# Hybrid transformer step: FFN, convolution, forgetting attention, memory attention, FFN

A Trainium2 kernel in raw Bass, and a series of changes to it. Each change is traced through the code, then its result is given.

The kernel keeps the activations transposed in `xT` and passes them through an FFN, a convolution mixer, a fox attention loop, a memory attention loop and a second FFN. PE computes every projection as three float32r products of high and low halves (`split3`). ScalarE does the activations and many copies, VectorE the normalisations and the `resid` additions, Pool many of the high/low splits, and the sync engine the loads and stores. All matmul output goes through the eight 512-column banks of `PS`, which successive phases share. Order between engines comes only from counted semaphores such as `proj`, `nrm`, `expd`, `orow`, `odone` and `resid`, whose thresholds grow with the iteration number.

## The inputs

The reference program's inputs, by name, type and shape:

~~~text
x_prompt: float32 [1, 1024, 1024]
x_sample: float32 [1, 32, 1024]
cache_fox_k: float32 [1, 1, 128, 8, 64]
cache_fox_v: float32 [1, 1, 128, 8, 64]
cache_fox_logf: float32 [1, 1, 128, 8]
state_conv: float32 [1, 1, 2, 256]
cache_mem_k: float32 [1, 1, 256, 4, 64]
cache_mem_v: float32 [1, 1, 256, 4, 64]
mem_prompt: float32 [1, 256, 1024]
norm_ffn1: float32 [1, 1024]
w_ffn1_gate: float32 [1, 1024, 2816]
w_ffn1_up: float32 [1, 1024, 2816]
w_ffn1_down: float32 [1, 2816, 1024]
norm_mix: float32 [1, 1024]
w_in: float32 [1, 1024, 2568]
b_forget: float32 [1, 8]
conv_w: float32 [1, 3, 256]
conv_b: float32 [1, 256]
q_norm_fox: float32 [1, 64]
k_norm_fox: float32 [1, 64]
q_norm_mem: float32 [1, 64]
k_norm_mem: float32 [1, 64]
norm_mem: float32 [1, 1024]
w_mem_kv: float32 [1, 1024, 512]
w_out: float32 [1, 1024, 1024]
norm_ffn2: float32 [1, 1024]
w_ffn2_gate: float32 [1, 1024, 2816]
w_ffn2_up: float32 [1, 1024, 2816]
w_ffn2_down: float32 [1, 2816, 1024]
norm_final: float32 [1, 1024]
~~~

## The kernel

This version passes the check below. Parts that the changes do not touch are left out, as marked.

~~~python
import concourse.bass as bass
import concourse.mybir as mybir
from concourse.alu_op_type import AluOpType as ALU
from contextlib import ExitStack, nullcontext
F32 = mybir.dt.float32
F32R = mybir.dt.float32r
BF16 = mybir.dt.bfloat16
ACT = mybir.ActivationFunctionType
AX = mybir.AxisListType
P = 128
EPS = 1e-6
MASKED = -1e30
EXP_LN_SET = "natural_log_exp_and_others"
SILU_SET = "silu_and_others"
def hybrid_step(nc, i, o):
    D = i["x_prompt"].shape[2]
    SEQ = i["x_prompt"].shape[1]
    DEC = i["x_sample"].shape[1]
    PAST = i["cache_fox_k"].shape[2]
    NMEM = i["mem_prompt"].shape[1]
    DFF = i["w_ffn1_gate"].shape[2]
    HD = i["q_norm_fox"].shape[1]
    CONV = i["state_conv"].shape[3]
    FH = i["b_forget"].shape[1]
    FOX = FH * HD
    MEM = i["w_mem_kv"].shape[2] // 2
    T = SEQ + DEC
    KT = D // P
    PAIR = P // HD
    CHUNKS = [(0, 384), (384, 384), (768, T - 768)]
    CN = 384
    TILES = [(t * P, min(P, T - t * P)) for t in range((T + P - 1) // P)]
    NT = len(TILES)
    PT = SEQ // P
    NF = DFF // (2 * P)
    KEYS = SEQ + PAST + DEC
# ... lines 37 to 40 left out
    SCALE = float(HD) ** -0.5
    ctx = ExitStack()
    with ctx:
        def sb(name, shape, dt=F32, scope=ctx):
            return scope.enter_context(nc.sbuf_tensor(name, shape, dt))
        def sem(name):
            return ctx.enter_context(nc.semaphore(name))
        PS = ctx.enter_context(nc.psum_tensor("banks", [P, 8 * 512], F32))
        def bank(b, n, rows=P):
            return PS[0:rows, 512 * b:512 * b + n]
        xT = sb("xT", [P, KT, T])
# ... lines 52 to 85 left out
        hf = sb("h_f32", [P, 4, CN], F32, fs)
        fs.close()
        ms_ = ExitStack()
        mixh = sb("mix_hi", [P, T], F32R, ms_)
        mixl = sb("mix_lo", [P, T], F32R, ms_)
        mixf = sb("mix_f32", [P, T], F32, ms_)
        qz = sb("qT_by_head", [P, PAIR, T], F32, ms_)
        qT = qz[:, 0, :]
        vT = sb("vT", [P, T], F32, ms_)
        hsq = sb("head_squares", [P, 2, CN], F32, ms_)
        hr0 = sb("head_r0", [P, 2, CN], F32, ms_)
        hr = sb("head_rstd", [P, CN], F32, ms_)
        cs = ExitStack()
        cin = sb("conv_in", [P, T + 4], F32, cs)
# ... lines 100 to 106 left out
        FL = sb("logf_rows", [FH, KEYS], F32, cs)
        FC = sb("F_rows", [FH, KEYS], F32, cs)
        FN = sb("minusF_rows", [FH, KEYS], F32, cs)
# ... lines 110 to 125 left out
            vtok=sb("mv_by_token", [P, 2, P], F32, es), ck=sb("cache_mk", [P, 2, P], F32, es),
            cv=sb("cache_mv", [P, 2, P], F32, es), prob=sb("mprobs", [P, 2, NMEM], F32, es),
            pT=sb("mprobsT", [P, 2, NMEM], F32, es), osb=sb("mo_by_token", [P, 2, P], F32, es),
            m=sb("mrow_max", [P, 20], F32, es), b=sb("mrow_bias", [P, 20], F32, es),
            s=sb("mrow_sum", [P, 20], F32, es), r=sb("mrow_rsum", [P, 20], F32, es))
        memtok = sb("mem_by_token", [P, 2, D], F32, es)
        memsq = PS[:, 0:D]
        memf = [b[:, 0:4 * NMEM].rearrange("p (k n) -> p k n", k=4) for b in (mixf, vT)]
        memh = sb("memT_hi", [P, KT, NMEM], F32R, es)
        meml = sb("memT_lo", [P, KT, NMEM], F32R, es)
        es.close()
        ms_.close()
        negF_rows = nc.dram_tensor("negF_rows", (FH, KEYS), F32, kind="Internal").ap()
# ... lines 139 to 142 left out
        def semaphores(tag, names):
            return {n: sem(f"{tag}_{n}") for n in names.split()}
        x0 = semaphores("x0", "loaded0 loaded1 loaded2 turned copied_lo copied_hi")
        FFN = [semaphores(f"ffn{n}", "loaded_a loaded_b dloaded hi_a hi_b lo_a lo_b dhi dlo gate_done up_done silu_done "
                    "act_made act_hi act_lo down_done resid") for n in (1, 2)]
        NORM = [semaphores(f"norm{n}", "squares sums mean rough dve hi lo") for n in (1, 2, 3)]
        fg = semaphores("forget", "wloaded wsplit proj dve act past turned copied stored")
        LOOPS = {k: semaphores(k, "wloaded oloaded w_hi w_lo o_hi o_lo proj odone resid mix stored" + more)
                 for k, more in (("conv", " state_loaded act dve"), ("fox", " dve"), ("mem", ""))}
        ATT = {k: semaphores(k + "_att", "cloaded squares sums rough nrm vcopied tturned tcopied scores smax expd pturned "
# ... lines 153 to 156 left out
        ITER = {"conv": CONV // P, "fox": FOX // P, "mem": MEM // P}
        ORDER = ["conv", "fox", "mem"]
        ROW0 = {"conv": 0, "fox": CONV, "mem": CONV + FOX}
        WG = [i["w_ffn1_gate"][0], i["w_ffn2_gate"][0]]
        WU = [i["w_ffn1_up"][0], i["w_ffn2_up"][0]]
        WD = [i["w_ffn1_down"][0], i["w_ffn2_down"][0]]
# ... lines 163 to 165 left out
        def cols(w, start, n=P):
            return w.rearrange("(k p) n -> p k n", p=P)[:, :, bass.ds(start, n)]
        def repeated(eng, n):
            return nullcontext(0) if n == 1 else eng.Fori(0, n)
        wait_regs = {}
        def wait_apart(eng, sem_, value):
            if not isinstance(value, int):
                r = wait_regs.get(str(eng.engine)) or eng.alloc_register(f"wait_{eng.engine}")
                wait_regs[str(eng.engine)] = r
                eng.reg_add(r, value - 1, 1)
                value = r
            eng.wait_ge(s_const, 12)
            eng.wait_ge(sem_, value)
        def split3(eng, out, w_hi, w_lo, x_hi, x_lo, first, last):
            eng.matmul(out, w_hi, x_hi, start=first, stop=False)
            eng.matmul(out, w_hi, x_lo, start=False, stop=False)
            return eng.matmul(out, w_lo, x_hi, start=False, stop=last)
        block = ctx.enter_context(nc.Block())
        NA = 2 * NT
        UNITS = [(a // 2, a % 2) for a in range(NA)]
        FOXU = [(t, j, TILES[t][1], (t + 1) * P if t < PT else PAST + DEC) for t, j in UNITS]
        MEMU = [(t, j, TILES[t][1], NMEM) for t, j in UNITS]
        KIND = {"fox": FOXU, "mem": MEMU}
        def kblocks(kind, a):
            W = KIND[kind][a][3]
            return [(c, min(P, W - c)) for c in range(0, W, P)]
        def groups(kind, a):
            k = kblocks(kind, a)
            return [k[g:g + 4] for g in range(0, len(k), 4)]
        def turn_order(kind):
            seq = [("p", 0, g) for g in range(len(groups(kind, 0)))]
            for a in range(NA):
                if a + 1 < NA:
                    seq += [("p", a + 1, g) for g in range(len(groups(kind, a + 1)))]
                if a % 2 == 0 and a >= 2:
                    seq.append(("o", a // 2 - 1, 0))
            seq.append(("o", NT - 1, 0))
            return {x: n for n, x in enumerate(seq)}
        TURN = {k: turn_order(k) for k in ("fox", "mem")}
        NTURN = {k: len(TURN[k]) for k in TURN}
        PROJ = {"fox": [("k", 0, c) for c in range(3)] + [("q", 1, c) for c in range(3)] +
                       [("v", 2, c) for c in range(3)],
                "mem": [("q", 0, c) for c in range(3)] + [("k", 1, 0), ("v", 2, 0)]}
        PBANK = {"fox": [0, 1, 2, 3, 4, 5, 0, 1, 2], "mem": [0, 1, 2, 3, 4]}
        NORMED = {k: [n for n, u in enumerate(PROJ[k]) if u[0] != "v"] for k in PROJ}
        NV = {k: sum(u[0] == "v" for u in PROJ[k]) for k in PROJ}
        def span(kind, n):
            what, _, c = PROJ[kind][n]
            return (0, NMEM) if kind == "mem" and what != "q" else CHUNKS[c]
        def pieces(kind, n):
            what, _, c = PROJ[kind][n]
            s, w = span(kind, n)
            if what == "q":
                return [("q0", s, 0, w), ("q1", s, 0, w)]
            if kind == "mem" or s + w <= SEQ:
                return [("k", s, 0, w)]
            return [("k", s, 0, SEQ - s), ("k", SEQ + PAST, SEQ - s, DEC)]
        def nrm_count(kind, m):
            return sum(3 + len(pieces(kind, n)) for n in NORMED[kind][:m + 1])
        NRM = {k: nrm_count(k, len(NORMED[k]) - 1) for k in PROJ}
        TT = {"fox": [("k", 0, 4), ("k", 4, 4), ("k", 8, 1), ("c", 0, 1), ("v", 0, 4), ("v", 4, 4), ("v", 8, 1)],
              "mem": [("k", 0, 2), ("c", 0, 2), ("v", 0, 2)]}
        NTT = {k: len(TT[k]) for k in TT}
        TTV = {k: [n for n, g in enumerate(TT[k]) if g[0] == "v"] for k in TT}
        def tile_rows(kind, t):
            return TILES[t][1] if kind == "fox" else P
        def tok_source(kind, what, t):
            n = tile_rows(kind, t)
            if what == "v":
                return vT[:, t * P:t * P + n]
            kT = (fx if kind == "fox" else mm_)["kT"]
            at = t * P if kind == "mem" or t < PT else SEQ + PAST
            return kT[:, at:at + n]
        BUF = {"fox": fx, "mem": mm_}
        CPIECES = [(0, 384, 0, 0), (384, 384, 0, 1), (768, SEQ - 768, 0, 2), (SEQ, DEC, 2, 2)]
        CBANK = [3, 4, 5, 6, 7, 0, 1, 2, 3]
        MBANK = [4, 0, 4]
        OBANK = {"conv": 4, "fox": 0, "mem": 0}
        def rsum_step(a):
            return 2 * a if a else 1
        def ocopy_step(a):
            return 2 * a + 3 if a < NA - 1 else 2 * NA
        @block.sync
        def _(sp):
            def load_x(c):
                for t in range(3 * c, 3 * c + 3):
                    s, n = TILES[t]
                    src = xp[s:s + n, :] if t < PT else xsm[:, :]
                    sp.dma_start(xtok[0:n, t, :], src).then_inc(x0[f"loaded{c}"], 16)
            load_x(0)
            load_x(1)
# ... lines 257 to 267 left out
            def load_gu(n, g, j):
                f = FFN[n]
                for half, w in enumerate((WG[n], WU[n])):
                    sp.dma_start(raw[:, 2 * j + half, :].rearrange("p (k n) -> p k n", k=KT),
                                 cols(w, g * 2 * P + j * P)).then_inc((f["loaded_a"], f["loaded_b"])[j], 16)
            def load_down(n, g):
                for j in range(2):
                    sp.dma_start(rawd[:, j, :], WD[n][bass.ds(g * 2 * P + j * P, P), :]).then_inc(FFN[n]["dloaded"], 16)
# ... lines 276 to 289 left out
            def load_mixer(kind, it):
                L = LOOPS[kind]
                src = {"conv": [(w_in, U0), (w_in, C0), (w_in, B0)], "fox": [(w_in, K0), (w_in, Q0), (w_in, V0)],
                       "mem": [(w_in, QM0), (w_kv, 0), (w_kv, MEM)]}[kind]
                for b, (w, c) in enumerate(src):
                    sp.dma_start(raw[:, b, :].rearrange("p (k n) -> p k n", k=KT), cols(w, it * P + c))\
                      .then_inc(L["wloaded"], 16)
            def load_out(kind, it):
                sp.dma_start(raw[:, 3, :], w_out[bass.ds(it * P + ROW0[kind], P), :]).then_inc(LOOPS[kind]["oloaded"], 16)
# ... lines 299 to 306 left out
            def step_ahead(kind, it):
                L = LOOPS[kind]
                sp.wait_ge(L["w_lo"], 3 * it + 3)
                load_mixer(kind, it + 1)
            def out_ahead(kind, it):
                sp.wait_ge(LOOPS[kind]["o_lo"], it + 1)
                load_out(kind, it + 1)
            def next_loop(kind):
                prev = ORDER[ORDER.index(kind) - 1]
                n = ITER[prev]
                sp.wait_ge(LOOPS[prev]["w_lo"], 3 * n)
                load_mixer(kind, 0)
                sp.wait_ge(LOOPS[prev]["o_lo"], n)
                load_out(kind, 0)
            L = LOOPS["conv"]
# ... lines 322 to 352 left out
            def attention_io(kind, it, more):
                L, A, B = LOOPS[kind], ATT[kind], BUF[kind]
# ... lines 355 to 407 left out
        def _(pool):
# ... lines 409 to 436 left out
            def gu_lo(n, g, j):
                f = FFN[n]
                pool.wait_ge((f["hi_a"], f["hi_b"])[j], g + 1)
                pool.tensor_tensor(wlo[:, 2 * j:2 * j + 2, :], raw[:, 2 * j:2 * j + 2, :],
                                   whi[:, 2 * j:2 * j + 2, :].bitcast(F32), ALU.subtract)\
                    .then_inc((f["lo_a"], f["lo_b"])[j], 1)
# ... lines 443 to 455 left out
            def ffn(n):
                with repeated(pool, NF - 1) as g:
                    ffn_group(n, g, True)
                ffn_group(n, NF - 1, False)
# ... lines 460 to 464 left out
            def w_lo(L, it, b):
                pool.tensor_tensor(wlo[:, b, :], raw[:, b, :], whi[:, b, :].bitcast(F32), ALU.subtract)\
                    .then_inc(L["w_lo"], 1)
            def o_lo(L):
                pool.tensor_tensor(wlo[:, 3, :], raw[:, 3, :], whi[:, 3, :].bitcast(F32), ALU.subtract)\
                    .then_inc(L["o_lo"], 1)
            def conv_lo(it):
                L = LOOPS["conv"]
                for b in range(3):
                    pool.wait_ge(L["w_hi"], 3 * it + b + 1)
                    w_lo(L, it, b)
                pool.wait_ge(L["o_hi"], it + 1)
                o_lo(L)
            def split_in(kind, it, before):
                L = LOOPS[kind]
                before()
                wait_apart(pool, L["wloaded"], 48 * it + 48)
                for b in range(3):
                    pool.tensor_copy(whi[:, b, :], raw[:, b, :]).then_inc(L["w_hi"], 1)
                    pool.wait_ge(L["w_hi"], 3 * it + b + 1)
                    w_lo(L, it, b)
            def split_out(kind, it, before):
                L = LOOPS[kind]
                before()
                wait_apart(pool, L["oloaded"], 16 * it + 16)
                pool.tensor_copy(whi[:, 3, :], raw[:, 3, :]).then_inc(L["o_hi"], 1)
                pool.wait_ge(L["o_hi"], it + 1)
                o_lo(L)
# ... lines 493 to 506 left out
            def used(kind, it):
                n = 9 if kind == "conv" else len(PROJ[kind])
                return lambda: pool.wait_ge(LOOPS[kind]["proj"], n * it + n)
            def out_used(kind, it):
                return lambda: pool.wait_ge(LOOPS[kind]["odone"], 24 * it + 24)
            def mix_split_conv(it):
                L = LOOPS["conv"]
                for p in range(4):
                    s, w = CPIECES[p][0:2]
                    pool.wait_ge(L["act"], 12 * it + 3 * p + 3)
                    pool.tensor_tensor(mixl[:, s:s + w], mixf[:, s:s + w], mixh[:, s:s + w].bitcast(F32),
                                       ALU.subtract).then_inc(L["mix"], 1)
            def mix_split(kind, it):
                L = LOOPS[kind]
                for t in range(NT):
                    s, w = TILES[t]
                    wait_apart(pool, ATT[kind]["pcopied"], NTURN[kind] * it + TURN[kind]["o", t, 0] + 1)
                    pool.tensor_copy(mixh[:, s:s + w], mixf[:, s:s + w]).then_inc(L["mix"], 1)
                    pool.wait_ge(L["mix"], 2 * NT * it + 2 * t + 1)
                    pool.tensor_tensor(mixl[:, s:s + w], mixf[:, s:s + w], mixh[:, s:s + w].bitcast(F32),
                                       ALU.subtract).then_inc(L["mix"], 1)
            for it in range(ITER["conv"]):
                last = it + 1 == ITER["conv"]
                mix_split_conv(it)
                if last:
                    split_in("fox", 0, used("conv", it))
                    split_out("fox", 0, out_used("conv", it))
                else:
                    conv_lo(it + 1)
            with repeated(pool, ITER["fox"] - 1) as it:
                split_in("fox", it + 1, used("fox", it))
                mix_split("fox", it)
                split_out("fox", it + 1, out_used("fox", it))
            split_in("mem", 0, used("fox", ITER["fox"] - 1))
            mix_split("fox", ITER["fox"] - 1)
            split_out("mem", 0, out_used("fox", ITER["fox"] - 1))
# ... lines 543 to 560 left out
        def _(act):
            def x_copy(t):
                s, n = TILES[t]
                act.wait_ge(x0["turned"], 2 * t + 1)
                act.activation(xT[:, 0:4, s:s + n],
                               bank(2 * (t % 2), 512).rearrange("p (k n) -> p k n", k=4)[:, :, 0:n],
                               ACT.Copy).then_inc(x0["copied_lo"], 1)
            def norm_squares(n, c, ready):
                s, w = CHUNKS[c]
                ready(c)
                if c:
                    act.wait_ge(NORM[n]["sums"], 3 * c)
                act.activation(nsq[:, :, 0:w], xT[:, :, s:s + w], ACT.Square).then_inc(NORM[n]["squares"], 1)
            def rough(sem_, at, ms, r0):
                act.activation(r0, ms, ACT.Ln, bias=epsc[0:ms.shape[0], 0:1]).then_inc(sem_, 1)
                act.wait_ge(sem_, at + 1)
                act.activation(r0, r0, ACT.Exp, scale=-0.5).then_inc(sem_, 1)
            def norm_rest(n, c):
                N = NORM[n]
# ... lines 580 to 587 left out
            def norm(n, ready):
                norm_squares(n, 0, ready)
                norm_squares(n, 1, ready)
                norm_rest(n, 0)
                norm_squares(n, 2, ready)
                norm_rest(n, 1)
                norm_rest(n, 2)
            def gu_hi(n, g, j):
                f = FFN[n]
                act.wait_ge((f["loaded_a"], f["loaded_b"])[j], 32 * g + 32)
                act.activation(whi[:, 2 * j:2 * j + 2, :], raw[:, 2 * j:2 * j + 2, :], ACT.Copy)\
                    .then_inc((f["hi_a"], f["hi_b"])[j], 1)
# ... lines 600 to 614 left out
            def ffn(n):
                nc.scalar.preload_act_table_set(SILU_SET)
                with repeated(act, NF - 1) as g:
                    ffn_group(n, g, True)
                ffn_group(n, NF - 1, False)
            nc.scalar.preload_act_table_set(EXP_LN_SET)
            act.wait_ge(s_const, 12)
            def x_ready(c):
                act.wait_ge(x0["copied_lo"], 3 * c + 3)
                act.wait_ge(x0["copied_hi"], 3 * c + 3)
# ... lines 625 to 640 left out
            def conv_hi(it):
                L = LOOPS["conv"]
# ... lines 643 to 652 left out
            def conv_step(it):
                L = LOOPS["conv"]
# ... lines 655 to 673 left out
            def pair_step(kind, it):
                A, B, L = ATT[kind], BUF[kind], LOOPS[kind]
                NP, NM = len(PROJ[kind]), len(NORMED[kind])
# ... lines 677 to 690 left out
                for q, (what, t0, nt) in enumerate(TT[kind]):
# ... lines 692 to 694 left out
                    if what == "c":
                        at = SEQ if kind == "fox" else NMEM
                        act.activation(B["kT"][:, at:at + nt * P], src, ACT.Copy).then_inc(A["tcopied"], 1)
                    else:
                        dst = B["ktok" if what == "k" else "vtok"]
# ... lines 700 to 712 left out
                def turned(key):
# ... lines 714 to 716 left out
                    if key[0] == "o":
                        s, w = TILES[key[1]]
                        act.activation(mixf[:, s:s + w], PS[:, b:b + w], ACT.Copy).then_inc(A["pcopied"], 1)
                        return
                    a = key[1]
# ... lines 722 to 751 left out
            def head_rough(kind, it, m):
                A = ATT[kind]
                w = span(kind, NORMED[kind][m])[1]
                n = len(NORMED[kind]) * it + m
                act.wait_ge(A["sums"], n + 1)
                rough(A["rough"], 2 * n, bank(6 + m % 2, w), hr0[:, m % 2, 0:w])
            with repeated(act, ITER["fox"]) as it:
                pair_step("fox", it)
            act.wait_ge(mp["loaded"], 16)
            act.wait_ge(LOOPS["fox"]["resid"], 24 * ITER["fox"] + 4)
            for t in range(2):
                if t:
                    act.wait_ge(mp["act"], t)
                act.activation(memsq, memtok[:, t, :], ACT.Square, accum_out=tiny[:, t:t + 1])\
                    .then_inc(mp["act"], 1)
            act.wait_ge(mp["dve"], 1)
# ... lines 768 to 773 left out
            gu_hi(1, 0, 1)
            norm(2, lambda c: act.wait_ge(LOOPS["mem"]["resid"], 24 * (ITER["mem"] - 1) + 8 * (c + 1) + 4))
            ffn(1)
            nc.scalar.preload_act_table_set(EXP_LN_SET)
# ... lines 778 to 788 left out
        def _(dve):
# ... lines 790 to 794 left out
            def x_copy(t):
                s, n = TILES[t]
                dve.wait_ge(x0["turned"], 2 * t + 2)
                dve.tensor_copy(xT[:, 4:8, s:s + n],
                                bank(1 + 2 * (t % 2), 512).rearrange("p (k n) -> p k n", k=4)[:, :, 0:n])\
                   .then_inc(x0["copied_hi"], 1)
            def rstd(sem_, at, ms, r0, r):
                dve.scalar_tensor_tensor(r, ms, EPS, r0, ALU.add, ALU.mult).then_inc(sem_, 1)
                dve.wait_ge(sem_, at + 1)
                dve.scalar_tensor_tensor(r, r, -0.5, r0, ALU.mult, ALU.mult).then_inc(sem_, 1)
                dve.wait_ge(sem_, at + 2)
                dve.scalar_tensor_tensor(r, r, 1.5, r0, ALU.add, ALU.mult).then_inc(sem_, 1)
                dve.wait_ge(sem_, at + 3)
            def norm_chunk(n, c):
                N = NORM[n]
# ... lines 810 to 814 left out
                def lo(k):
                    dve.wait_ge(N["hi"], KT * c + k + 1)
                    dve.tensor_tensor(hl[:, k, s:s + w], hf[:, k % 4, 0:w], hh[:, k, s:s + w].bitcast(F32),
                                      ALU.subtract).then_inc(N["lo"], 1)
                for k in range(KT):
                    if KT * c + k >= 4:
                        dve.wait_ge(N["lo"], KT * c + k - 3)
                    dve.scalar_tensor_tensor(hf[:, k % 4, 0:w], xT[:, k, s:s + w], gain[:, n, k:k + 1],
                                             nr[:, 0:w], ALU.mult, ALU.mult).then_inc(N["dve"], 1)
                    if k >= 2:
                        lo(k - 2)
# ... lines 826 to 856 left out
            def conv_step(it):
                L = LOOPS["conv"]
                for p, (s, w, sh, c) in enumerate(CPIECES):
                    col = s - CHUNKS[c][0]
                    base = 16 * it + 4 * p
                    def proj(which):
                        b = 512 * CBANK[3 * c + which] + col
                        return PS[:, b:b + w]
# ... lines 865 to 875 left out
                    for tap in range(2):
                        dve.wait_ge(L["dve"], base + 1 + tap)
                        dve.scalar_tensor_tensor(cacc[:, s:s + w], cin[:, s + sh + tap:s + sh + tap + w],
                                                 cvw[:, tap, it:it + 1], cacc[:, s:s + w], ALU.mult, ALU.add)\
                           .then_inc(L["dve"], 1)
                    dve.wait_ge(L["dve"], base + 3)
                    dve.tensor_tensor(mixf[:, s:s + w], cacc[:, s:s + w], proj(2), ALU.mult).then_inc(L["dve"], 1)
            def resid(kind, it):
                L = LOOPS[kind]
                for m in range(24):
                    c, d = divmod(m, KT)
                    s, w = CHUNKS[c]
                    dve.wait_ge(L["odone"], 24 * it + m + 1)
                    dve.tensor_tensor(xT[:, d, s:s + w], xT[:, d, s:s + w], bank(OBANK[kind] + m % 4, w), ALU.add)\
                       .then_inc(L["resid"], 1)
            for it in range(ITER["conv"]):
                conv_step(it)
# ... lines 893 to 902 left out
                if it == 0:
                    for c, (s, w) in enumerate(CHUNKS):
                        dve.wait_ge(fg["proj"], c + 1)
                        dve.tensor_scalar(fz[:, s:s + w], bank(c, w, FH), bfor[:, 0:1], None, ALU.add).then_inc(fg["dve"], 1)
                    dve.wait_ge(fg["dve"], 3)
                    dve.scalar_tensor_tensor(fe[:, :], fz[:, :], -1.0, fz[:, :], ALU.mult, ALU.max).then_inc(fg["dve"], 1)
                    dve.wait_ge(fg["past"], 1)
                    dve.tensor_copy(FL[:, SEQ:SEQ + PAST], bank(3, PAST, FH)).then_inc(fg["dve"], 1)
            dve.wait_ge(fg["dve"], 9)
            dve.tensor_scalar(FN[:, :], FC[:, :], -1.0, None, ALU.mult).then_inc(fg["dve"], 1)
            for n, (dst, b) in enumerate(((ltok, 0), (Ftok, 1))):
                dve.wait_ge(fg["turned"], n + 1)
                dve.tensor_copy(dst[:, 0:PT, :], bank(b, PT * FH).rearrange("p (t h) -> p t h", h=FH))\
                   .then_inc(fg["copied"], 1)
                dve.tensor_copy(dst[0:DEC, PT, :], PS[0:DEC, 512 * b + PT * FH:512 * b + NT * FH])\
                   .then_inc(fg["copied"], 1)
            def pair_step(kind, it):
                A, B, L = ATT[kind], BUF[kind], LOOPS[kind]
                NM = len(NORMED[kind])
                dst = {"q0": qz[:, 0, :], "q1": qz[:, 1, :], "k": B["kT"]}
                part = {"q0": slice(0, HD), "q1": slice(HD, P), "k": slice(0, P)}
                g = {"q": hgain[:, 4:5] if kind == "fox" else hgain[:, 5:6],
                     "k": hgain[:, 1:2] if kind == "fox" else hgain[:, 3:4]}
                for m, n in enumerate(NORMED[kind]):
                    w = span(kind, n)[1]
                    at = NRM[kind] * it + nrm_count(kind, m - 1)
                    dve.wait_ge(A["rough"], 2 * (NM * it + m) + 2)
                    if m:
                        dve.wait_ge(A["nrm"], at)
                    rstd(A["nrm"], at, bank(6 + m % 2, w), hr0[:, m % 2, 0:w], hr[:, 0:w])
                    for what, c0, b0, pn in pieces(kind, n):
                        b = 512 * PBANK[kind][n] + b0
                        r = part[what]
                        dve.scalar_tensor_tensor(dst[what][r, c0:c0 + pn], PS[r, b:b + pn], g[what[0]][r],
                                                 hr[r, b0:b0 + pn], ALU.mult, ALU.mult).then_inc(A["nrm"], 1)
                if kind == "fox":
                    dve.tensor_copy(Fp[:, 0:PT, :], Ftok[:, 0:PT, bass.ds(it * PAIR, PAIR)]).then_inc(L["dve"], 1)
                    dve.tensor_copy(Fp[0:DEC, PT, :], Ftok[0:DEC, PT, bass.ds(it * PAIR, PAIR)]).then_inc(L["dve"], 1)
                    dve.wait_ge(L["dve"], 2 * it + 2)
                    dve.wait_ge(A["cloaded"], 64 * it + 64)
                def smax(a):
# ... lines 944 to 958 left out
                    else:
                        dve.reduce_max(m, sc, axis=AX.X).then_inc(A["smax"], 1)
                        dve.wait_ge(A["smax"], 2 * NA * it + 2 * a + 1)
                        dve.tensor_scalar(b, m, -1.0, None, ALU.mult).then_inc(A["smax"], 1)
                def rsum(a):
                    rows = KIND[kind][a][2]
                    dve.wait_ge(A["expd"], NA * it + a + 1)
                    dve.reciprocal(B["r"][0:rows, a:a + 1], B["s"][0:rows, a:a + 1]).then_inc(A["orow"], 1)
# ... lines 967 to 969 left out
                for a in range(NA):
# ... lines 971 to 976 left out
                    dve.wait_ge(A["orow"], 2 * NA * it + rsum_step(a))
                    if t >= 2 and j == 0:
                        dve.wait_ge(A["pturned"], NTURN[kind] * it + TURN[kind]["o", t - 2, 0] + 1)
                    dve.tensor_scalar(B["osb"][0:rows, t % 2, HD * j:HD * (j + 1)], bank(6 + j, HD, rows),
                                      B["r"][0:rows, a:a + 1], None, ALU.mult).then_inc(A["orow"], 1)
                resid(kind, it)
            dve.wait_ge(LOOPS["conv"]["dve"], 16 * ITER["conv"])
            dve.memset(qz[HD:P, 0, :], 0.0).then_inc(s_smallc, 1)
            dve.memset(qz[0:HD, 1, :], 0.0).then_inc(s_smallc, 1)
            dve.wait_ge(fg["stored"], 48)
            with repeated(dve, ITER["fox"]) as it:
                pair_step("fox", it)
            dve.wait_ge(mp["act"], 2)
            dve.tensor_scalar(tiny[:, 2:4], tiny[:, 0:2], 1.0 / D, None, ALU.mult).then_inc(mp["dve"], 1)
            dve.wait_ge(mp["act"], 4)
            rstd(mp["dve"], 1, tiny[:, 2:4], tiny[:, 14:16], tiny[:, 12:14])
# ... lines 993 to 1027 left out
        def _(pe):
            pe.wait_ge(s_const, 12)
            def x_turn(t):
                s, n = TILES[t]
# ... lines 1032 to 1035 left out
                for k in range(KT):
                    b = 512 * (2 * (t % 2) + k // 4) + P * (k % 4)
                    mm = pe.transpose(PS[:, b:b + n], xtok[0:n, t, k * P:(k + 1) * P], ident[0:n, 0:n])
                    if k % 4 == 3:
                        mm.then_inc(x0["turned"], 1)
            def norm_mean(n, c):
                w = CHUNKS[c][1]
                if c == 2:
                    pe.wait_ge(NORM[n]["squares"], c + 1)
                    for k in range(KT):
                        mm = pe.matmul(bank(MBANK[n] + c, w), onesD[:, :], nsq[:, k, 0:w], start=k == 0,
                                       stop=k == KT - 1)
                    mm.then_inc(NORM[n]["mean"], 1)
                    return
                pe.wait_ge(NORM[n]["sums"], 3 * c + 3)
                pe.matmul(bank(MBANK[n] + c, w), onesD[:, :], nsum[:, 0:w], start=True, stop=True).then_inc(NORM[n]["mean"], 1)
            def product(b, block, x_hi, x_lo, s, w, fresh=None):
                for k in range(KT):
                    if fresh:
                        n, c = fresh
                        pe.wait_ge(NORM[n]["lo"], KT * c + k + 1)
                    ks = slice(k * P, (k + 1) * P)
                    mm = split3(pe, bank(b, w), whi[:, block, ks], wlo[:, block, ks], x_hi[:, k, s:s + w],
                                x_lo[:, k, s:s + w], k == 0, k == KT - 1)
                return mm
            def ffn(n):
                f = FFN[n]
                m = 2 * n
                def group(g, first):
# ... lines 1065 to 1076 left out
                    for e in range(24):
                        c, d = divmod(e, KT)
                        s, w = CHUNKS[c]
                        if d == 0:
                            pe.wait_ge(f["act_lo"], 6 * g + 3 + c + 1)
                        pe.wait_ge(f["resid"], 24 * g + e + 1)
                        for j in range(2):
                            mm = split3(pe, bank(4 + e % 4, w), whid[:, j, d * P:(d + 1) * P],
                                        wlod[:, j, d * P:(d + 1) * P], acth[:, j, s:s + w], actl[:, j, s:s + w],
                                        j == 0, j == 1)
                        mm.then_inc(f["down_done"], 1)
                group(0, True)
                with pe.Fori(1, NF) as g:
# ... lines 1090 to 1097 left out
            def forget_gates():
                pe.wait_ge(fg["wsplit"], 6)
                for c, (s, w) in enumerate(CHUNKS):
                    for k in range(KT):
                        mm = split3(pe, bank(c, w), wfh[:, k, :], wfl[:, k, :], hh[:, k, s:s + w],
                                    hl[:, k, s:s + w], k == 0, k == KT - 1)
                    mm.then_inc(fg["proj"], 1)
                pe.wait_ge(fg["wloaded"], 32)
                pe.transpose(bank(3, PAST, FH), pastl[:, :], ident[:, :]).then_inc(fg["past"], 1)
            def out_product(kind, it, count):
                L = LOOPS[kind]
                pe.wait_ge(L["o_lo"], it + 1)
                for m in range(24):
                    c, d = divmod(m, KT)
                    s, w = CHUNKS[c]
                    if d == 0:
                        wait_apart(pe, L["mix"], count[-1] * it + count[c])
                    pe.wait_ge(L["resid"], 24 * it + m + 1)
                    split3(pe, bank(OBANK[kind] + m % 4, w), whi[:, 3, d * P:(d + 1) * P], wlo[:, 3, d * P:(d + 1) * P],
                           mixh[:, s:s + w], mixl[:, s:s + w], True, True).then_inc(L["odone"], 1)
            L = LOOPS["conv"]
            for it in range(ITER["conv"]):
                for c, (s, w) in enumerate(CHUNKS):
                    if it == 0 and c == 0:
                        norm_mean(1, 0)
                    for b in range(3):
                        if it == 0 and b == 1 and c < 2:
                            norm_mean(1, c + 1)
                        q = 3 * c + b
                        if c == 0:
                            pe.wait_ge(L["w_lo"], 3 * it + b + 1)
                        if it and q == 1:
                            pe.wait_ge(L["resid"], 24 * it + 4)
                        if it == 0 and q == 1:
                            pe.wait_ge(FFN[0]["resid"], 24 * NF + 4)
                        if it == 0 and q in (5, 6):
                            pe.wait_ge(NORM[1]["dve"], 11 * (0, 2)[q - 5] + 3)
                        if it == 1 and q == 0:
                            pe.wait_ge(fg["dve"], 5)
                        if q == 8:
                            pe.wait_ge(L["act"], 12 * it + 1)
                        product(CBANK[q], b, hh, hl, s, w, (1, c) if it == 0 and b == 0 else None)\
                            .then_inc(L["proj"], 1)
                pe.wait_ge(L["dve"], 16 * it + 8)
                out_product("conv", it, (1, 2, 4))
                if it == 0:
                    forget_gates()
            pe.wait_ge(fg["dve"], 9)
            for n, (src, b) in enumerate(((FL, 0), (FC, 1))):
                for t, (s, w) in enumerate(TILES):
                    at = s if t < PT else SEQ + PAST
                    mm = pe.transpose(PS[0:w, 512 * b + t * FH:512 * b + (t + 1) * FH], src[:, at:at + w],
                                      ident[0:FH, 0:FH])
                mm.then_inc(fg["turned"], 1)
            pe.wait_ge(fg["copied"], 4)
            def pair_step(kind, it):
                A, B, L = ATT[kind], BUF[kind], LOOPS[kind]
                NP, NM = len(PROJ[kind]), len(NORMED[kind])
                x = {("mem", "k"): (memh, meml), ("mem", "v"): (memh, meml)}
                def head_sums(m):
                    w = span(kind, NORMED[kind][m])[1]
                    pe.wait_ge(A["squares"], NM * it + m + 1)
                    if m >= 2:
                        pe.wait_ge(A["nrm"], NRM[kind] * it + nrm_count(kind, m - 2))
                    pe.matmul(bank(6 + m % 2, w), onesH[:, :], hsq[:, m % 2, 0:w], start=True, stop=True)\
                      .then_inc(A["sums"], 1)
                pe.wait_ge(L["resid"], 24 * it + 4)
                for n, (what, b, c) in enumerate(PROJ[kind]):
                    s, w = span(kind, n)
                    pe.wait_ge(L["w_lo"], 3 * it + b + 1)
                    if PBANK[kind][n] in PBANK[kind][:n]:
                        m = NORMED[kind].index(PBANK[kind].index(PBANK[kind][n]))
                        pe.wait_ge(A["nrm"], NRM[kind] * it + nrm_count(kind, m))
                    xh, xl = x.get((kind, what), (hh, hl))
                    product(PBANK[kind][n], b, xh, xl, s, w).then_inc(L["proj"], 1)
                    if n - 1 in NORMED[kind]:
                        head_sums(NORMED[kind].index(n - 1))
                def turn_tokens(q):
# ... lines 1176 to 1178 left out
                    for t in range(nt):
# ... lines 1180 to 1182 left out
                        else:
                            n = tile_rows(kind, t0 + t)
                            mm = pe.transpose(PS[0:n, b:b + P], tok_source(kind, what, t0 + t), ident[:, :])
                    mm.then_inc(A["tturned"], 1)
                def scores(a):
                    t, j, rows, W = KIND[kind][a]
                    s = t * P
                    k0 = {("fox", True): 0, ("fox", False): SEQ, ("mem", True): 0, ("mem", False): NMEM}[kind, t < PT]
                    if a >= 2:
                        if kind == "fox":
                            wait_apart(pe, A["smax"], 2 * NA * it + 2 * (a - 2) + 1)
                        else:
                            wait_apart(pe, A["expd"], NA * it + a - 1)
                    base = 1024 * (a % 2)
                    for c in range(0, W, 512):
                        n = min(512, W - c)
                        diag = kind == "fox" and c + n == W
                        mm = pe.matmul(PS[0:rows, base + c:base + c + n], qz[:, j, s:s + rows],
                                       B["kT"][:, k0 + c:k0 + c + n], start=True, stop=not diag)
                        if diag:
                            mm = pe.matmul(PS[0:rows, base + W - rows:base + W], identb[0:rows, 0:rows],
                                           maskb[0:rows, 0:rows], start=False, stop=True)
                    mm.then_inc(A["scores"], 1)
                def free_turn_bank(n):
                    if n >= 2:
                        wait_apart(pe, A["pcopied"], NTURN[kind] * it + n - 1)
                def turn_probs(a):
                    rows = KIND[kind][a][2]
                    pe.wait_ge(A["expd"], NA * it + a + 1)
                    for gi, g in enumerate(groups(kind, a)):
                        n = TURN[kind]["p", a, gi]
                        free_turn_bank(n)
                        for e, (c, kr) in enumerate(g):
                            b = 512 * (4 + n % 2) + e * P
                            mm = pe.transpose(PS[0:kr, b:b + rows], B["prob"][0:rows, a % 2, c:c + kr],
                                              ident[0:rows, 0:rows])
                        mm.then_inc(A["pturned"], 1)
                def weigh(a):
                    t, j, rows, W = KIND[kind][a]
# ... lines 1222 to 1226 left out
                    for e, (c, kr) in enumerate(kb):
# ... lines 1228 to 1233 left out
                        mm = pe.matmul(bank(6 + j, HD, rows), B["pT"][0:kr, a % 2, c:c + rows], v,
                                       start=(e == 0), stop=(e == len(kb) - 1))
                    mm.then_inc(A["pv"], 1)
                def turn_o(t):
                    n = TURN[kind]["o", t, 0]
                    rows = TILES[t][1]
                    pe.wait_ge(A["orow"], 2 * NA * it + ocopy_step(2 * t + 1))
                    free_turn_bank(n)
                    b = 512 * (4 + n % 2)
                    pe.transpose(PS[:, b:b + rows], B["osb"][0:rows, t % 2, :], ident[0:rows, 0:rows])\
                      .then_inc(A["pturned"], 1)
                pe.wait_ge(A["nrm"], NRM[kind] * it + NRM[kind])
                pe.wait_ge(A["cloaded"], (64 if kind == "fox" else 32) * (it + 1))
                for q in range(NTT[kind]):
# ... lines 1248 to 1262 left out
                    weigh(a)
                    if a % 2 == 0 and a >= 2:
                        turn_o(a // 2 - 1)
                turn_o(NT - 1)
                out_product(kind, it, (6, 12, 18))
            pe.wait_ge(LOOPS["conv"]["resid"], 24 * ITER["conv"] + 4)
            pe.wait_ge(s_smallc, 4)
            with repeated(pe, ITER["fox"]) as it:
                pair_step("fox", it)
            pe.wait_ge(mp["scaled"], 2)
            pe.wait_ge(LOOPS["fox"]["resid"], 24 * ITER["fox"] + 4)
            for k in range(KT):
                for t in range(2):
                    mm = pe.transpose(PS[:, 512 * k + t * P:512 * k + (t + 1) * P],
                                      memtok[:, t, k * P:(k + 1) * P], ident[:, :])
                mm.then_inc(mp["turned"], 1)
            pe.wait_ge(mp["split"], 4)
            with repeated(pe, ITER["mem"]) as it:
                pair_step("mem", it)
            pe.wait_ge(LOOPS["mem"]["resid"], 24 * ITER["mem"] + 4)
            norm_mean(2, 0)
            ffn(1)
            for t in range(NT):
                s, n = TILES[t]
                pe.wait_ge(FFN[1]["resid"], 24 * (NF - 1) + 8 * (t // 3 + 1) + 4)
                if t == 0:
                    pe.wait_ge(FFN[1]["act_made"], 6 * NF + 2)
                if t >= 2:
                    pe.wait_ge(fin["dve"], 6 * (t - 1))
                for k in range(KT):
                    b = 512 * (2 * (t % 2) + k // 4) + P * (k % 4)
                    mm = pe.transpose(PS[0:n, b:b + P], xT[:, k, s:s + n], ident[:, :])
                    if k % 4 == 3:
                        mm.then_inc(fin["turned"], 1)
_OUTS = ["y_prompt", "y_sample", "fox_k_prompt", "fox_v_prompt", "fox_logf_prompt", "conv_state_prompt",
         "mem_k_prompt", "mem_v_prompt", "fox_k_sample", "fox_v_sample", "fox_logf_sample", "conv_state_sample"]
def kernel(**inputs):
# ... lines 1300 to 1304 left out
    for name, a in inputs.items():
        a = np.ascontiguousarray(a)
        arrays[f"in_{name}"] = a
        ins[name] = nc.dram_tensor(f"in_{name}", a.shape, mybir.dt.from_np(a.dtype), kind="ExternalInput").ap()
# ... lines 1309 to 1318 left out
    outs = {n: nc.dram_tensor(f"out_{n}", s, F32, kind="ExternalOutput").ap() for n, s in zip(_OUTS, shapes)}
# ... lines 1320 to 1323 left out
~~~

## The check

Each version is built for the chip and then run in the instruction-level simulator with its race detector on. The run must end, and the outputs must be finite and agree with the reference within bounds. A version can fail by a data race (a PSUM bank conflict among them), a semaphore race, a deadlock, NaN or inf, wrong values, a read of memory that it has not written, or a refusal by the build. The simulator fills memory that was never written with NaN and refuses most reads of bytes that still belong to an earlier tile.

## Change 1, to the kernel above

~~~diff
--- before.py
+++ after.py
@@ -89,8 +89,7 @@
         mixh = sb("mix_hi", [P, T], F32R, ms_)
         mixl = sb("mix_lo", [P, T], F32R, ms_)
         mixf = sb("mix_f32", [P, T], F32, ms_)
-        qz = sb("qT_by_head", [P, PAIR, T], F32, ms_)
-        qT = qz[:, 0, :]
+        qT = sb("qT", [P, T], F32, ms_)
         vT = sb("vT", [P, T], F32, ms_)
         hsq = sb("head_squares", [P, 2, CN], F32, ms_)
         hr0 = sb("head_r0", [P, 2, CN], F32, ms_)
@@ -129,7 +128,7 @@
             m=sb("mrow_max", [P, 20], F32, es), b=sb("mrow_bias", [P, 20], F32, es),
             s=sb("mrow_sum", [P, 20], F32, es), r=sb("mrow_rsum", [P, 20], F32, es))
         memtok = sb("mem_by_token", [P, 2, D], F32, es)
-        memsq = PS[:, 0:D]
+        memsq = qT[:, 0:D]
         memf = [b[:, 0:4 * NMEM].rearrange("p (k n) -> p k n", k=4) for b in (mixf, vT)]
         memh = sb("memT_hi", [P, KT, NMEM], F32R, es)
         meml = sb("memT_lo", [P, KT, NMEM], F32R, es)
@@ -216,7 +215,7 @@
             what, _, c = PROJ[kind][n]
             s, w = span(kind, n)
             if what == "q":
-                return [("q0", s, 0, w), ("q1", s, 0, w)]
+                return [("q", s, 0, w)]
             if kind == "mem" or s + w <= SEQ:
                 return [("k", s, 0, w)]
             return [("k", s, 0, SEQ - s), ("k", SEQ + PAST, SEQ - s, DEC)]
@@ -919,8 +918,7 @@
             def pair_step(kind, it):
                 A, B, L = ATT[kind], BUF[kind], LOOPS[kind]
                 NM = len(NORMED[kind])
-                dst = {"q0": qz[:, 0, :], "q1": qz[:, 1, :], "k": B["kT"]}
-                part = {"q0": slice(0, HD), "q1": slice(HD, P), "k": slice(0, P)}
+                dst = {"q": qT, "k": B["kT"]}
                 g = {"q": hgain[:, 4:5] if kind == "fox" else hgain[:, 5:6],
                      "k": hgain[:, 1:2] if kind == "fox" else hgain[:, 3:4]}
                 for m, n in enumerate(NORMED[kind]):
@@ -932,9 +930,8 @@
                     rstd(A["nrm"], at, bank(6 + m % 2, w), hr0[:, m % 2, 0:w], hr[:, 0:w])
                     for what, c0, b0, pn in pieces(kind, n):
                         b = 512 * PBANK[kind][n] + b0
-                        r = part[what]
-                        dve.scalar_tensor_tensor(dst[what][r, c0:c0 + pn], PS[r, b:b + pn], g[what[0]][r],
-                                                 hr[r, b0:b0 + pn], ALU.mult, ALU.mult).then_inc(A["nrm"], 1)
+                        dve.scalar_tensor_tensor(dst[what][:, c0:c0 + pn], PS[:, b:b + pn], g[what],
+                                                 hr[:, b0:b0 + pn], ALU.mult, ALU.mult).then_inc(A["nrm"], 1)
                 if kind == "fox":
                     dve.tensor_copy(Fp[:, 0:PT, :], Ftok[:, 0:PT, bass.ds(it * PAIR, PAIR)]).then_inc(L["dve"], 1)
                     dve.tensor_copy(Fp[0:DEC, PT, :], Ftok[0:DEC, PT, bass.ds(it * PAIR, PAIR)]).then_inc(L["dve"], 1)
@@ -980,9 +977,6 @@
                     dve.tensor_scalar(B["osb"][0:rows, t % 2, HD * j:HD * (j + 1)], bank(6 + j, HD, rows),
                                       B["r"][0:rows, a:a + 1], None, ALU.mult).then_inc(A["orow"], 1)
                 resid(kind, it)
-            dve.wait_ge(LOOPS["conv"]["dve"], 16 * ITER["conv"])
-            dve.memset(qz[HD:P, 0, :], 0.0).then_inc(s_smallc, 1)
-            dve.memset(qz[0:HD, 1, :], 0.0).then_inc(s_smallc, 1)
             dve.wait_ge(fg["stored"], 48)
             with repeated(dve, ITER["fox"]) as it:
                 pair_step("fox", it)
@@ -1186,6 +1180,7 @@
                     mm.then_inc(A["tturned"], 1)
                 def scores(a):
                     t, j, rows, W = KIND[kind][a]
+                    hs = slice(HD * j, HD * (j + 1))
                     s = t * P
                     k0 = {("fox", True): 0, ("fox", False): SEQ, ("mem", True): 0, ("mem", False): NMEM}[kind, t < PT]
                     if a >= 2:
@@ -1197,8 +1192,8 @@
                     for c in range(0, W, 512):
                         n = min(512, W - c)
                         diag = kind == "fox" and c + n == W
-                        mm = pe.matmul(PS[0:rows, base + c:base + c + n], qz[:, j, s:s + rows],
-                                       B["kT"][:, k0 + c:k0 + c + n], start=True, stop=not diag)
+                        mm = pe.matmul(PS[0:rows, base + c:base + c + n], qT[hs, s:s + rows],
+                                       B["kT"][hs, k0 + c:k0 + c + n], start=True, stop=not diag)
                         if diag:
                             mm = pe.matmul(PS[0:rows, base + W - rows:base + W], identb[0:rows, 0:rows],
                                            maskb[0:rows, 0:rows], start=False, stop=True)
@@ -1266,7 +1261,6 @@
                 turn_o(NT - 1)
                 out_product(kind, it, (6, 12, 18))
             pe.wait_ge(LOOPS["conv"]["resid"], 24 * ITER["conv"] + 4)
-            pe.wait_ge(s_smallc, 4)
             with repeated(pe, ITER["fox"]) as it:
                 pair_step("fox", it)
             pe.wait_ge(mp["scaled"], 2)
~~~

The change replaces the zero-padded `qz` with one `qT`, contracts `scores` over each head's `hs` partitions, places `memsq` in `qT`, and drops the two memsets and the `s_smallc` wait. Two things are to be checked: whether each `scores` group, with its `maskb` matmul, sums exactly one head's product, and whether every write of `qT`, `memsq` included, is ordered against other accesses of those bytes.

`UNITS` gives j = a % 2 and `base = 1024 * (a % 2)`, so head 0 writes banks 0 and 1, and head 1 writes banks 2 and 3. Each 512-column chunk is one matmul with `start=True` over the 64 partitions of `hs`. For fox, only the last chunk gets a second matmul with `start=False`, which adds `maskb` to its last `rows` columns. Each group therefore holds one head's product, plus the mask where there is one, and no zero padding is read.

`pieces` gives one entry for "q", and `nrm_count` and the vector engine's loop both use it. Fox makes 13 counts for k and 12 for q, the 25 that PE awaits before `scores`. The first q write follows `A["rough"]`, hence `A["sums"]`, which PE issues after its conv `resid` wait. Those of later iterations follow `resid`, whose `odone` counts come from matmuls behind every earlier `scores`.

`memsq` needs D = 1024 columns and nine tiles make T larger. Its writes follow the last fox `resid`, and `dve.wait_ge(mp["act"], 2)` precedes the mem loop's q writes.

Verdict: it passes the check.

Result: the version passed the check.

## Change 2, to the kernel above

~~~diff
--- before.py
+++ after.py
@@ -1113,26 +1113,24 @@
                     if d == 0:
                         wait_apart(pe, L["mix"], count[-1] * it + count[c])
                     pe.wait_ge(L["resid"], 24 * it + m + 1)
-                    split3(pe, bank(OBANK[kind] + m % 4, w), whi[:, 3, d * P:(d + 1) * P], wlo[:, 3, d * P:(d + 1) * P],
+                    split3(pe, bank(m % 4, w), whi[:, 3, d * P:(d + 1) * P], wlo[:, 3, d * P:(d + 1) * P],
                            mixh[:, s:s + w], mixl[:, s:s + w], True, True).then_inc(L["odone"], 1)
             L = LOOPS["conv"]
             for it in range(ITER["conv"]):
+                if it:
+                    pe.wait_ge(L["resid"], 24 * it + 4)
                 for c, (s, w) in enumerate(CHUNKS):
-                    if it == 0 and c == 0:
-                        norm_mean(1, 0)
+                    if it == 0:
+                        norm_mean(1, c)
                     for b in range(3):
-                        if it == 0 and b == 1 and c < 2:
-                            norm_mean(1, c + 1)
                         q = 3 * c + b
                         if c == 0:
                             pe.wait_ge(L["w_lo"], 3 * it + b + 1)
-                        if it and q == 1:
-                            pe.wait_ge(L["resid"], 24 * it + 4)
                         if it == 0 and q == 1:
                             pe.wait_ge(FFN[0]["resid"], 24 * NF + 4)
                         if it == 0 and q in (5, 6):
                             pe.wait_ge(NORM[1]["dve"], 11 * (0, 2)[q - 5] + 3)
-                        if it == 1 and q == 0:
+                        if it == 1 and q == 1:
                             pe.wait_ge(fg["dve"], 5)
                         if q == 8:
                             pe.wait_ge(L["act"], 12 * it + 1)
~~~

The change makes `out_product` use banks 0 to 3 for every kind and moves several waits and `norm_mean` calls in the conv loop. Two things are to be checked: whether every bank that `product` and `out_product` write has been read out beforehand, as the `L["dve"]` and `fg["dve"]` waits must ensure, and whether `resid` reads the banks that `out_product` writes for each kind.

`CBANK[6:9]` puts chunk 2's three products in banks 1, 2 and 3. Before `out_product`, PE waits for `L["dve"]` at 16 * it + 8. The vector engine makes four counts per piece, so this covers pieces 0 and 1, which are chunks 0 and 1. Pieces 2 and 3 read chunk 2.

The wait before q = 8 reuses bank 3, `pe.wait_ge(L["act"], 12 * it + 1)`, shows that a piece's first product is read under the scalar engine's first count of three. For piece 2 that is count 12 * it + 7, reading bank 1. `out_product` asks for one `mix` count in chunk 0, behind `act` at 12 * it + 3. At m = 1 it writes `bank(m % 4, w)`, bank 1, with nothing ordering it after that read. PE and the scalar engine race on the bank.

`resid` still reads `bank(OBANK[kind] + m % 4, w)`: banks 0 to 3 for fox and mem, but 4 to 7 for conv. That second fault spoils values, which are compared only after the run, whereas the race arises in the first conv iteration.

Verdict: it fails with a data race.

Result: the version failed with a data race.

~~~text
PsumBankConflict: PSUM bank conflict (core 0): PE WRITE(banks) and the earlier Activation READ(banks) both use PSUM bank 1, partitions 0-31, and nothing orders them: the earlier instruction is Activation instruction #251 and engine PE is only synchronized with Activation instructions through #249. Two engines may not access one 2048-byte PSUM bank within the same 32-partition quadrant at the same time, reads included and whether or not their bytes overlap (here partitions 0-127 on Activation and 0-127 on PE): the bank is one single-ported RAM per partition and the hardware does not arbitrate. On trn2 the NEFF runs to completion and NRT reports TRAINIUM_NC_ERROR_TYPE_PSUM_COLLISION (NRT_EXEC_COMPLETED_WITH_ERR, code 1004), a colliding read can return corrupted data and a colliding Activation or DVE write is mostly dropped; measured for every pairing of a PE write, an Activation read or write and a DVE read or write in one block, clean across quadrants and across banks. Order the two with a semaphore wait, or put them on different banks. (neuron-cc's scheduler fences such pairs, in a pass concourse does not run; Tile serializes the accesses to each PSUM bank.)
[cut]
~~~

## Change 3, on top of change 1

~~~diff
--- before.py
+++ after.py
@@ -757,7 +757,6 @@
             with repeated(act, ITER["fox"]) as it:
                 pair_step("fox", it)
             act.wait_ge(mp["loaded"], 16)
-            act.wait_ge(LOOPS["fox"]["resid"], 24 * ITER["fox"] + 4)
             for t in range(2):
                 if t:
                     act.wait_ge(mp["act"], t)
~~~

The change removes the scalar engine's wait for the fox loop's `resid` count before the two Square activations that write `memsq`, here part of `qT`. Two things are to be checked: whether the remaining waits order every fox access of `qT`, the reads in `scores` included, before `memsq` is written, and whether `mp["loaded"]` suffices for the reads of `memtok` and the writes of `tiny`.

In the fox loop `qT` is written by the vector engine's `pair_step` and read by `scores`, behind PE's wait for all of `A["nrm"]`. `rsum(17)` waits for `A["expd"]` at NA * it + 18, so all 18 units have been exponentiated and their `scores` matmuls are complete. Its count goes to `A["orow"]`, and `turn_o(NT - 1)` waits for `ocopy_step(17)`, which is 2 * NA = 36.

The scalar engine's "o" copy into `mixf` consumes that transpose, so it follows every fox read of `qT`. The Squares come behind it on the same queue, which the Trainium skill's PSUM page calls strict FIFO. Afterwards `dve.wait_ge(mp["act"], 2)` holds back the mem loop's writes of `qT`.

The removed wait counted additions into `xT` from PSUM, neither `memtok` nor `tiny`. `act.wait_ge(mp["loaded"], 16)` is a DMA's full increment and stays before both reads of `memtok`. The Squares write separate columns of `tiny`, `act.wait_ge(mp["act"], t)` orders their shared `memsq`, and the vector engine reads `tiny[:, 0:2]` only after both counts.

Verdict: it passes the check.

Result: the version passed the check.
